# A change to a kernel

A Trainium2 kernel in raw Bass. Each change is traced through the code before it is run; then its result is given, and at the end why.

## The inputs

From the reference program:

~~~python
D_MODEL = 2048
BATCH = 1
SEQ = 256
DEPTH = 1
DEC_BATCH = 8
DEC_SEQ = 1
PAST_LEN = 2048
PAGE_SIZE = 128
N_META = 16
S5_WIDTH = D_MODEL // 2
S5_GROUP_CH = 16
S5_GROUPS = S5_WIDTH // S5_GROUP_CH
S5_STATE = 64
HG_WIDTH = D_MODEL - S5_WIDTH
HG_HEAD_DIM = 128
HG_HEADS = HG_WIDTH // HG_HEAD_DIM
HG_CHUNK = 64
IN_WIDTH = S5_WIDTH + 4 * HG_WIDTH
N_EXPERT_GROUPS = 4
EXPERTS_PER_GROUP = 8
N_EXPERTS = N_EXPERT_GROUPS * EXPERTS_PER_GROUP
EXPERT_TOP_K = 2
EXPERT_HIDDEN = D_MODEL // 4
EPS = 1e-6
kernel_name = "hymba_s5_hgrn2_hmoe_step"
~~~

The reference program's inputs, by name, type and shape:

~~~text
x_prompt: float32 [1, 256, 2048]
x_sample: float32 [8, 1, 2048]
state_s5_re: float32 [1, 8, 64, 64]
state_s5_im: float32 [1, 8, 64, 64]
state_hgrn: float32 [1, 8, 8, 128, 128]
meta_tokens: float32 [16, 2048]
norm_mix: float32 [1, 2048]
w_in: float32 [1, 2048, 5120]
s5_A_re: float32 [1, 64, 64]
s5_A_im: float32 [1, 64, 64]
s5_log_step: float32 [1, 64]
s5_B_re: float32 [1, 64, 64, 16]
s5_B_im: float32 [1, 64, 64, 16]
s5_C_re: float32 [1, 64, 16, 64]
s5_C_im: float32 [1, 64, 16, 64]
s5_D: float32 [1, 1024]
s5_w_glu: float32 [1, 1024, 1024]
s5_b_glu: float32 [1, 1024]
s5_out_gain: float32 [1, 1024]
hg_lb_logits: float32 [2, 1024]
hg_out_gain: float32 [1, 1024]
w_out: float32 [1, 2048, 2048]
norm_ffn: float32 [1, 2048]
w_coarse: float32 [1, 2048, 4]
b_coarse: float32 [1, 4]
w_fine: float32 [1, 2048, 32]
b_fine: float32 [1, 32]
w_gate: float32 [1, 32, 2048, 512]
w_up: float32 [1, 32, 2048, 512]
w_down: float32 [1, 32, 512, 2048]
norm_final: float32 [2048]
~~~

## The kernel

This version passes the check below. Parts that the changes do not touch are left out, as marked.

~~~python
import math
from contextlib import ExitStack
import concourse.bass as bass
from concourse import mybir
F32 = mybir.dt.float32
I32 = mybir.dt.int32
U32 = mybir.dt.uint32
U8 = mybir.dt.uint8
ALU = mybir.AluOpType
ACT = mybir.ActivationFunctionType
AX = mybir.AxisListType
P = 128
# ... lines 13 to 17 left out
BIG = 1024.0
# ... lines 19 to 30 left out
def hymba_step(nc, t):
    SEQ, D = t["x_prompt"].shape[1:]
    NS = t["x_sample"].shape[0]
    NM = t["meta_tokens"].shape[0]
# ... lines 35 to 40 stand in the diff
    N5 = W5 // P
    NJ = G5 * P5 // P
    HG = t["hg_out_gain"].shape[1]
    NH = HG // P
    NE, _, FH = t["w_gate"].shape[1:]
    NG = t["w_coarse"].shape[2]
    EG = NE // NG
    KF = FH // P
    CB = 256
    CAP = 64
# ... lines 51 to 54 left out
    with ctx:
        def sb(name, shape, dt=F32):
# ... lines 57 to 63 left out
        ident = sb("ident", [P, P])
        ones = sb("ones", [P, P])
        upper = sb("upper", [P, P])
        vecs = sb("vecs", [P, 80])
# ... lines 68 to 90 left out
        uT, gT = c(N5, T), c(NH, T)
        gT_at, x1_at = N5 * T, c.at
        qT, GT, kT = c(NH, T), c(NH, T), c(NH, T)
        xnT_at = c.at
        xnT = c(KD, T)
        tab_at = c.at
        turn_table = c(2, NJ, 33)
        rest_at = c.at
        c = Carver(arena, rest_at)
# ... lines 100 to 106 stand in the diff
        Braw, BP = [c(NJ, C5), c(NJ, C5)], [c(N5, P), c(N5, P)]
        Craw, CP = [c(N5, P5), c(N5, P5)], [c(N5, 2, P5), c(N5, 2, P5)]
# ... lines 109 to 127 left out
        vrow, h0row, r5 = c(P), c(2, 2, P), c(12, P)
        assert c.at <= x1_at
        xraw = Carver(arena, x1_at)(3, D)
# ... lines 131 to 133 left out
        BT, CT = [c(N5, P), c(N5, P)], [c(N5, P), c(N5, P)]
# ... lines 135 to 161 left out
        xgT = [c(KD, CAP), c(KD, CAP)]
        sg, up, hh = c(FH), c(FH), c(FH)
        hT = c(KF, CAP)
        lg, c8, e8, pick, f8 = c(3, NG + NE), c(3, 8), c(3, NG), c(3, NG, EG), c(3, EG)
        OH0, OH1, Mr = c(3, NE), c(3, NE), c(3, NE)
        assert c.at <= x1_at
# ... lines 168 to 174 stand in the diff
        bias36 = c(NG + NE)
        tid, valid, pgi, dv, w0, w1, grp, e0, e1 = (c(3) for _ in range(9))
        ohg = c(3, NG)
        iota32, slotid = c(NE), c(CAP)
# ... lines 179 to 186 left out
        idx_dst = [sb(f"idx_dst{i}", [CAP, 1], U32) for i in range(2)]
# ... lines 188 to 190 left out
        PB = [ctx.enter_context(nc.psum_tensor(f"bank{i}", [P, 512], F32)) for i in range(8)]
# ... lines 192 to 194 left out
        V_MIX, V_FFN, V_D, V_BGLU, V_G5, V_LB0, V_LB1, V_GH = 0, KD, 32, 40, 48, 56, 64, 72
        def sems(names):
            return [sem(n) for n in names.split()]
        x_loaded = [sem(f"x_loaded{i}") for i in range(3)]
        vec_loaded, s5_loaded, bc_loaded, wr_loaded = sems("vec_loaded s5_loaded bc_loaded wr_loaded")
        slot_loaded = [sem(f"slot_loaded{i}") for i in range(6)]
        pool_consts, dve_consts, act_step, dve_step, pool_step = sems("pool_consts dve_consts act_step dve_step pool_step")
        x_rms, xn_made, xt_done, xt_copied, vec_t, vec_copied = sems("x_rms xn_made xt_done xt_copied vec_t vec_copied")
        lb_in, lb_exp = sems("lb_in lb_exp")
        s5_exp_in, s5_exp, s5_sin_in, s5_sin, s5r_ready = sems("s5_exp_in s5_exp s5_sin_in s5_sin s5r_ready")
        par_t, par_copied, ang_ready, table_ready = sems("par_t par_copied ang_ready table_ready")
        mat_ready, mat_t, mat_copied = sems("mat_ready mat_t mat_copied")
        proj_done, proj_read, v_summed, g_done, g_read, silu_done = sems(
            "proj_done proj_read v_summed g_done g_read silu_done")
        bu_done, bu_read, turn_ready, turn_used = sems("bu_done bu_read turn_ready turn_used")
        h_ready, h_used, y_done, y5_ready, fin_copied = sems("h_ready h_used y_done y5_ready fin_copied")
        gelu_done, k_ready, lnf_done, G_ready = sems("gelu_done k_ready lnf_done G_ready")
        diff_ready, exp_ready, qk_ready, att_done, att_read = sems("diff_ready exp_ready qk_ready att_done att_read")
        kgt_done, kgt_copied, st_done, st_ready, o_done, o_copied = sems("kgt_done kgt_copied st_done st_ready o_done o_copied")
# ... lines 214 to 216 left out
        S0_decayed, v_stored, v_spread, S1_ready, os_done = sems("S0_decayed v_stored v_spread S1_ready os_done")
        os_copied, os_turned, samp_copied = sems("os_copied os_turned samp_copied")
        glu_done, glu_read, y5g_ready, sq_ready, ss_done, rt_ready, yT_ready = sems(
            "glu_done glu_read y5g_ready sq_ready ss_done rt_ready yT_ready")
        banks_clear, rstd_ready, spread_done, spread_read = sems("banks_clear rstd_ready spread_done spread_read")
        fin_t, fin_read, fin_stored = sems("fin_t fin_read fin_stored")
        x_again, out_done, x1_ready = sems("x_again out_done x1_ready")
        squares_ready, r_sum, r_rms, x1_stored, xt2_done, xt2_copied = sems(
# ... lines 225 to 232 stand in the diff
        moe_done, gfin_loaded, ysum_done, f_rms, out_ready, out_stored = sems(
            "moe_done gfin_loaded ysum_done f_rms out_ready out_stored")
        yrow_loaded = [sem(f"yrow_loaded{i}") for i in range(3)]
        ysum_pool, rstd_last, out_ready_pool = sems("ysum_pool rstd_last out_ready_pool")
        PART_AT = {"u": 0, "q": W5, "f": W5 + HG, "v": W5 + 2 * HG, "g": W5 + 3 * HG}
        NB = W5 // CB
        STEPS = [(part, m) for part in "ufqv" for m in range(NB)]
        NW, NO = len(STEPS), D // CB
# ... lines 241 to 250 left out
        for j in range(NJ):
            at = EIGHTHS * NB + j * EIGHTHS * (NW - NB) // NJ
            S5_TILES[divmod(at, EIGHTHS)] = j
# ... lines 254 to 259 stand in the diff
        CHUNKS = ((0, P), (P, P), (2 * P, LAST))
# ... lines 261 to 284 left out
        def _(sp):
            def load_gate_up(e, q):
                w = t["w_gate"] if q % 2 == 0 else t["w_up"]
                half = D // 2
                src = w[0][bass.ds(e, 1), (q // 2) * half:(q // 2 + 1) * half, :]
                sp.dma_start(slot(MOE_SLOT[q], KD // 2), src.rearrange("a (k p) n -> p (a k) n", p=P)) \
                    .then_inc(slot_loaded[MOE_SLOT[q]], 16)
            def load_down(e, s):
                half = FH // 2
                src = t["w_down"][0][bass.ds(e, 1), (s - 4) * half:(s - 3) * half, :]
                sp.dma_start(slot(s, KF // 2), src.rearrange("a (k p) n -> p (a k) n", p=P)) \
                    .then_inc(slot_loaded[s], 16)
            def pre_load(n):
# ... lines 298 to 305 left out
                if n < OUT_AT:
                    part, m = STEPS[n] if n < NW else HEAD_BLOCKS[n - NW][:2]
                    if part == "glu":
                        src = t["s5_w_glu"][0, :, m * 2 * CB:(m + 1) * 2 * CB]
                    else:
                        c0 = PART_AT[part] + m * CB
                        src = t["w_in"][0, :, c0:c0 + CB]
                else:
                    o = n - OUT_AT
# ... lines 315 to 323 stand in the diff
                if b >= 3:
                    sp.wait_ge(os_done, b - 2)
                    sp.wait_ge(S0_stored[b % 3], 16 * (b // 3))
                else:
                    sp.wait_ge(y5_ready, N5)
                    sp.wait_ge(v_summed, NB)
                sp.dma_start(S0[b % 3], t["state_hgrn"][0, b].rearrange("h k v -> k h v")).then_inc(S0_loaded[b % 3], 16)
            def spread_v(b):
                if b:
                    sp.wait_ge(S1_ready, b)
                sp.dma_start(vk, v_dram[b:b + 1, :].broadcast_to([P, HG])).then_inc(v_spread, 16)
            sp.wait_ge(v_summed, NB)
            sp.dma_start(v_dram, v_tok[LAST:TT[2], 2, :]).then_inc(v_stored, 16)
# ... lines 337 to 353 left out
            for tile in range(3):
                for at, rows in token_rows(tile):
                    sp.dma_start(x1[at:at + rows.shape[0], tile, :], rows).then_inc(x_again, 16)
# ... lines 357 to 377 left out
            for tile in range(3):
                sp.dma_start(x1_dram[tile * P:tile * P + TT[tile], :], x1[0:TT[tile], tile, :]).then_inc(x1_stored, 16)
            sp.wait_ge(logit_done, 1)
# ... lines 381 to 392 stand in the diff
                    sp.dma_start(y[0:P - NM, :], x1[NM:P, 0, :]).then_inc(out_stored, 16)
# ... lines 394 to 401 left out
            for b in range(2):
# ... lines 403 to 412 stand in the diff
            for z, name in enumerate(("state_s5_re", "state_s5_im")):
                src = t[name][0].rearrange("(h b) (j g) p -> h b j (g p)", g=2, h=2)
                for half in range(2):
                    act.dma_start(h0row[:, z, half, :], src[half].rearrange("b j n -> (b j) n")).then_inc(s5_loaded, 16)
            step = Chain(act, act_step)
            def token_rms(src, scratch, tile, signal):
                n = TT[tile]
                s = token_stats[0:n, tile:tile + 1]
                step.link(nc.scalar.activation(scratch[0:n, :], src[0:n, tile, :], ACT.Square, accum_out=s))
# ... lines 422 to 428 stand in the diff
                act.dma_start(Braw[z], t[bn][0].rearrange("(j g) p c -> (g p) j c", g=2)).then_inc(bc_loaded, 16)
                act.dma_start(Craw[z], t[cn][0].rearrange("(i g) c p -> (g c) i p", g=8)).then_inc(bc_loaded, 16)
            act.dma_start(bias36[:, 0:NG], t["b_coarse"].broadcast_to([P, NG])).then_inc(wr_loaded, 16)
            act.dma_start(bias36[:, NG:NG + NE], t["b_fine"].broadcast_to([P, NE])).then_inc(wr_loaded, 16)
# ... lines 433 to 441 left out
            def evac(n, b):
# ... lines 443 to 449 stand in the diff
                    ins = nc.scalar.activation(GT[:, i, :], bank[:, 0:T], ACT.Sigmoid)
                elif part == "q":
                    ins = nc.scalar.activation(qT[:, i, :], bank[:, 0:T], ACT.Copy, scale=float(P) ** -0.5)
                elif b == 0:
                    ins = nc.scalar.activation(v_tok[:, 0:2, m * CB:(m + 1) * CB],
                                               bank[:, 0:2 * CB].rearrange("p (a n) -> p a n", a=2), ACT.Copy)
# ... lines 456 to 460 left out
                ins.then_inc(proj_read, 1)
            def keep_last(j):
                act.wait_ge(h_ready, j + 1)
                nc.scalar.activation(fin[:, :, :, j], Hst[j % NHST][:, :, TP - 1:T], ACT.Copy).then_inc(fin_copied, 1)
            for n in range(NW):
# ... lines 466 to 469 left out
                if STEPS[n] == ("f", 0):
                    act.wait_ge(xt_done, 12)
# ... lines 472 to 482 left out
            act.wait_ge(y5_ready, N5)
            nc.scalar.activation(uT, uT, ACT.Gelu_apprx_tanh).then_inc(gelu_done, 1)
# ... lines 485 to 504 left out
            for h in range(NH):
                b = h % 2
                act.wait_ge(glu_done, h + 1)
                nc.scalar.activation(sgT[:, h, :], PB[2][:, 0:T], ACT.Sigmoid,
                                     bias=vecs[:, V_BGLU + h:V_BGLU + h + 1]).then_inc(glu_read, 1)
# ... lines 510 to 515 left out
                else:
                    act.wait_ge(g_read, NH)
                    nc.scalar.activation(gT, gT, ACT.Silu).then_inc(silu_done, 1)
                    for i in range(N5):
                        act.wait_ge(y5g_ready, i + 1)
                        nc.scalar.activation(sgT[:, i, :], uT[:, i, :], ACT.Square).then_inc(sq_ready, 1)
# ... lines 522 to 537 left out
            for z, (pn, sn) in enumerate((("s5_re_prompt", "s5_re_sample"), ("s5_im_prompt", "s5_im_sample"))):
                act.dma_start(t[pn][0, 0].rearrange("(j g) p -> j (g p)", g=2), fin_rows[0:NJ, z, 0, :]).then_inc(fin_stored, 16)
                rows = t[sn][0].rearrange("b (j g) p -> (b j) (g p)", g=2)
                act.dma_start(rows[0:2 * NJ], fin_rows[NJ:3 * NJ, z, 0, :]).then_inc(fin_stored, 16)
                act.dma_start(rows[2 * NJ:5 * NJ], fin_rows[0:3 * NJ, z, 1, :]).then_inc(fin_stored, 16)
                act.dma_start(rows[5 * NJ:8 * NJ], fin_rows[0:3 * NJ, z, 2, :]).then_inc(fin_stored, 16)
# ... lines 544 to 563 left out
            def round_act(R):
                with act.Fori(0, NE // 2) as i:
                    for b in range(2):
# ... lines 567 to 569 left out
                        nc.scalar.activation(sg[0:CAP, :], PB[b][0:CAP, :], ACT.Silu, scale=rcol[b][:, 0:1])
                        nc.scalar.activation(up[0:CAP, :], PB[b][CAP:P, :], ACT.Copy).then_inc(act_ready, 1)
                        act.wait_ge(down_done, x * 2 + 2)
                        act.wait_ge(rows_free, x + 1)
                        for cc in range(4):
                            ins = nc.scalar.activation(yout[b][0:CAP, cc * 512:(cc + 1) * 512],
# ... lines 576 to 582 stand in the diff
                s = token_stats[0:n, tile:tile + 1]
                step.link(nc.scalar.activation(ynorm[0:n, :], x1[0:n, tile, :], ACT.Square, accum_out=s))
                nc.scalar.activation(s, s, ACT.Sqrt, bias=eps_col[0:n, :], scale=1.0 / D).then_inc(f_rms, 1)
        @block.gpsimd
        def _(pool):
            def made(ins):
                ins.then_inc(pool_consts, 1)
            made(pool.memset(ident[:, :], 0.0))
# ... lines 591 to 623 left out
            for h in range(NH):
                b = h % 2
                if h == 1:
                    pool.wait_ge(h_ready, NJ)
# ... lines 628 to 640 left out
            pool.engine_nop().then_inc(rows_free, 1)
            pool.engine_nop().then_inc(rows_free, 1)
            pool.wait_ge(x1_stored, 48)
            last_token, last_row = pool.to_reg(T - 1), pool.to_reg(2 * T - 1)
            def gather(g, p):
                pool.wait_ge(idx_ready, g + 1)
# ... lines 647 to 650 left out
            def round_rows(R):
                if not is_first(R):
                    pool.wait_ge(tr_done, R * (NE + 1) + 1)
                gather(R * (NE + 1), 0)
                with pool.Fori(0, NE // 2) as i:
                    for b in range(2):
                        x = i * 2 + (R * NE + b)
                        g = i * 2 + (R * (NE + 1) + b + 1)
                        pool.wait_ge(tr_done, g)
# ... lines 660 to 666 left out
                        pool.sem_inc(rows_free, 1)
# ... lines 668 to 670 left out
            def add_rows(tile):
                n = TT[tile]
                pool.wait_ge(yrow_loaded[tile], 32)
                xt = x1[0:n, tile, cols]
                step.link(pool.tensor_tensor(xt, xt, yrow[2 * tile][0:n, cols], ALU.add))
                pool.tensor_tensor(xt, xt, yrow[2 * tile + 1][0:n, cols], ALU.add).then_inc(ysum_pool, 1)
            def norm_rows(i, tile):
                n = TT[tile]
                pool.wait_ge(rstd_last, i + 1)
                xt = x1[0:n, tile, cols]
                step.link(pool.tensor_tensor(xt, xt, gfin[0:n, cols], ALU.mult))
# ... lines 682 to 712 stand in the diff
                    ins = pe.matmul(bank[at:at + TT[2], 0:CB], lhs[k][:, 2 * P:T], w[:, k, :], start=(k < 4), stop=(k >= KD - 4),
                                    tile_position=(0, at))
                return ins
            def project(n, eighth_work):
                part, _ = STEPS[n]
                s = n % PRE_SLOTS
                w = slot(s, KD)
                pe.wait_ge(slot_loaded[s], 16 * (n // PRE_SLOTS + 1))
                if n == 0:
# ... lines 722 to 730 stand in the diff
                                if k % 4 == 0:
                                    eighth_work(tile * 4 + k // 4)
                                ins = pe.matmul(bank[:, tile * CB:(tile + 1) * CB], xnT[:, k, tile * P:(tile + 1) * P],
                                                w[:, k, :], start=(k == 0), stop=(k == KD - 1))
                    elif part == "v":
                        ins = last_tile(bank, [xnT[:, k] for k in range(KD)], w)
                    else:
                        for k in range(KD):
                            if k % 4 == 0:
                                eighth_work(b * 4 + k // 4)
# ... lines 741 to 766 stand in the diff
                    pe.wait_ge(s5r_ready, 1)
                    pe.wait_ge(vec_copied, 1)
                    for q, row in enumerate((3, 5, 8, 9, 6, 7)):
                        ins = pe.transpose(PB[7][:, P + q * NJ:P + (q + 1) * NJ], r5[0:NJ, row, :], ident[0:NJ, 0:NJ])
# ... lines 771 to 776 left out
                else:
                    pe.wait_ge(mat_ready, n)
                    pe.wait_ge(par_copied, 2)
                    for z in range(2):
                        for q in range(2):
                            bank = PB[4 + 2 * z + q]
                            if n == 2:
                                pe.wait_ge(mat_copied, 2 * z + q + 1)
                            for a in range(4):
                                i = 4 * q + a
                                src = BP[z][:, i, :] if n == 1 else CP[z][:, i].rearrange("p a b -> p (a b)")
                                ins = pe.transpose(bank[:, a * P:(a + 1) * P], src, ident[:, :])
                            ins.then_inc(mat_t, 1)
            for n in range(NW):
                def between(q):
                    if (n, q) in PARAMETERS_AT:
# ... lines 793 to 803 stand in the diff
                if ks[0] == 0:
# ... lines 805 to 807 left out
                for k in ks:
                    ins = pe.matmul(PB[2][:, 0:T], slot(s, KD)[:, k, (i % 2) * P:(i % 2 + 1) * P], xnT[:, k, :],
                                    start=(k == 0), stop=(k == KD - 1))
                if ks[-1] == KD - 1:
                    ins.then_inc(g_done, 1)
            def sum_y5(i):
                pe.wait_ge(sq_ready, i + 1)
                ins = pe.matmul(PB[2][:, 0:T], ones[:, :], sgT[:, i, :], start=(i == 0), stop=(i == N5 - 1))
                if i == N5 - 1:
                    ins.then_inc(ss_done, 1)
            def sum_head(h):
                pe.wait_ge(o_copied, h + 1)
                pe.wait_ge(kgt_copied, NH)
                ins = pe.matmul(PB[7][0:NH, 0:TP], one_of_eight[:, NH - 1 - h:2 * NH - 1 - h], qT[:, h, 0:TP],
# ... lines 822 to 830 stand in the diff
            pe.wait_ge(v_summed, NB)
            for h in range(NH):
                b = h % 2
                cols = slice(h * P, (h + 1) * P)
# ... lines 835 to 849 left out
                for l in range(8):
# ... lines 851 to 853 left out
                    bank = PB[4 + l % 2]
# ... lines 855 to 888 left out
                for half in range(2):
                    for a in range(4):
                        ins = pe.matmul(PB[half][32 * a:32 * a + NS, 0:P], q_own[:, 4 * half + a, h, :],
                                        S0[h % 3][:, 4 * half + a, :], start=(h == 0), stop=(h == NS - 1),
                                        tile_position=(0, 32 * a))
# ... lines 894 to 897 left out
            for hd in range(NH):
                half, a = hd // 4, hd % 4
                rows = slice(32 * a, 32 * a + NS)
# ... lines 901 to 908 left out
            pe.wait_ge(sq_ready, N5 + 1)
# ... lines 910 to 933 left out
            def logits_of(o):
                for kk in range(2):
# ... lines 936 to 939 left out
                    ins = pe.matmul(PB[6][64 * kk:64 * kk + NG + NE, 0:T], wr[:, k, :], xn2T[:, k, :], start=(k < 2), stop=(k >= KD - 2),
                                    tile_position=(0, 64 * kk))
                if o == NO - 1:
                    ins.then_inc(part_logits, 1)
            for o in range(NO):
# ... lines 945 to 947 left out
                for b in range(2):
                    unit = 2 * o + b
# ... lines 950 to 953 left out
                    if unit >= 4:
                        pe.wait_ge(x1_ready, unit - 3)
# ... lines 956 to 980 left out
            pe.nop().then_inc(tr_done, 1)
            def list_of(g, e):
                pe.wait_ge(oh_ready, g + 1)
# ... lines 984 to 986 left out
                ins.then_inc(list_done, 1)
            def turn_64(out, rows, waits):
                eye = ident[0:CAP, 0:CAP]
                return pe.matmul(out, rows, eye, start=True, stop=True) if waits else pe.transpose(out, rows, eye)
            def transpose_rows(p):
                for k in range(KD):
                    ins = turn_64(PB[4 + k // 8][:, (k % 8) * CAP:(k % 8 + 1) * CAP], xg[p][0:CAP, k * P:(k + 1) * P], k == 0)
                ins.then_inc(tr_done, 1)
            def round_pe(R):
# ... lines 996 to 1002 stand in the diff
                transpose_rows(0)
                with pe.Fori(0, NE // 2) as i:
# ... lines 1005 to 1011 stand in the diff
                            sg_, su_ = MOE_SLOT[2 * half], MOE_SLOT[2 * half + 1]
                            pe.wait_ge(slot_loaded[sg_], x * 16 + 16 * (FILLS[sg_] + 1))
                            pe.wait_ge(slot_loaded[su_], x * 16 + 16 * (FILLS[su_] + 1))
                            for k in range(KD // 2):
                                kk = half * (KD // 2) + k
                                for at, s in ((0, sg_), (CAP, su_)):
                                    ins = pe.matmul(PB[b][at:at + CAP, :], xgT[b][:, kk, :], slot(s, KD // 2)[:, k, :],
                                                    start=(kk == 0), stop=(kk == KD - 1))
# ... lines 1020 to 1043 left out
        def _(dve):
            step = Chain(dve, dve_step)
            TS, TTo, STT = nc.vector.tensor_scalar, nc.vector.tensor_tensor, nc.vector.scalar_tensor_tensor
            nc.vector.memset(ones[:, :], 1.0)
# ... lines 1048 to 1073 stand in the diff
            TTo(lb_tmp[:, 1, :], vecs[:, V_LB1:V_LB1 + 8], lb_tmp[:, 2, :], ALU.subtract).then_inc(lb_in, 1)
            R = [r5[0:NJ, q, :] for q in range(12)]
            two = [r.rearrange("p (a b) -> p a b", a=2) for r in R]
            stepc = R[2][:, 2:4].unsqueeze(2).broadcast_to([NJ, 2, P5])
# ... lines 1078 to 1089 left out
            TS(R[5], R[5], PI_BELOW, -PI_BELOW, ALU.min, ALU.max).then_inc(s5_sin_in, 1)
# ... lines 1091 to 1154 left out
            TS(ang_sin, ang_sin, 0.5, -0.5, ALU.min, ALU.max).then_inc(ang_ready, 1)
# ... lines 1156 to 1158 left out
            TS(ang_cos, ang_cos, 0.5, -0.5, ALU.min, ALU.max).then_inc(ang_ready, 1)
            fr, fi = (sc5[:, q, :].unsqueeze(2).broadcast_to([P, NJ, C5]) for q in (4, 5))
            for z in range(2):
# ... lines 1162 to 1165 left out
                for g in range(2):
                    rows = slice(64 * g, 64 * g + 64)
# ... lines 1168 to 1181 left out
            def make_k(h):
                dve.wait_ge(proj_read, 4 * NB)
                step.link(TS(GT[:, h, :], GT[:, h, :], one_minus_lb[:, h:h + 1], lb[:, h:h + 1], ALU.mult, ALU.add))
                step.add(nc.vector.tensor_copy(fs[:, h, :], GT[:, h, TP:T]))
                TS(kT[:, h, :], GT[:, h, :], -1.0, 1.0, ALU.mult, ALU.add).then_inc(k_ready, 1)
# ... lines 1187 to 1192 left out
            def add_v_parts(n):
                m = STEPS[n][1]
                dve.wait_ge(proj_read, 2 * n + 2)
                v = v_part[0:TT[2]]
                step.link(TTo(v[:, 0:2, :], v[:, 0:2, :], v[:, 2:4, :], ALU.add))
                TTo(v_tok[0:TT[2], 2, m * CB:(m + 1) * CB], v[:, 0, :], v[:, 1, :], ALU.add).then_inc(v_summed, 1)
# ... lines 1199 to 1210 stand in the diff
                step.add(TTo(M1[:, 0], re[:, 0:TP], cos, ALU.mult))
                step.add(TTo(M1[:, 1], im[:, 0:TP], cos, ALU.mult))
                step.add(TTo(M2[:, 0], im[:, 0:TP], sin, ALU.mult))
                step.add(TTo(M2[:, 1], re[:, 0:TP], sin, ALU.mult))
                step.add(TTo(hst[:, 0, TP:T], re[:, TP:T], Zs[:, 0, :, j], ALU.add))
                TTo(hst[:, 1, TP:T], im[:, TP:T], Zs[:, 1, :, j], ALU.add).then_inc(bu_read, 1)
# ... lines 1217 to 1219 left out
                for z in range(2):
                    step.add(nc.vector.tensor_tensor_scan(Gs[:, z], sc5[:, 0, j:j + 1].broadcast_to([P, TP]), Wt[:, z], 0.0,
# ... lines 1222 to 1226 left out
                step.add(TTo(M2[:, 1], Gs[:, 0], sin, ALU.mult))
                step.settle()
# ... lines 1229 to 1235 stand in the diff
                    make_k(j - F_TILE)
                if j >= G_TILE:
# ... lines 1238 to 1241 left out
            add_v_parts(NW - 1)
            dve.wait_ge(proj_read, 2 * NW)
# ... lines 1244 to 1246 left out
            dve.wait_ge(y5_ready, N5)
# ... lines 1248 to 1258 left out
            for h in range(NH):
# ... lines 1260 to 1273 left out
                for l in range(8):
# ... lines 1275 to 1278 left out
                    bank = PB[4 + l % 2]
# ... lines 1280 to 1286 left out
                    if h == NH - 1:
                        dve.wait_ge(glu_read, NH)
                        TTo(uT[:, l, :], uT[:, l, :], sgT[:, l, :], ALU.mult).then_inc(y5g_ready, 1)
# ... lines 1290 to 1334 left out
            def copy_block(o):
                for kk in range(2):
                    k = 2 * o + kk
                    dve.wait_ge(xt2_done, k + 1)
                    TS(xn2T[:, k, :], PB[4 + kk][:, 0:T], vecs[:, V_FFN + k:V_FFN + k + 1], None, ALU.mult).then_inc(xt2_copied, 1)
            for o in range(NO):
                for b in range(2):
                    unit = 2 * o + b
                    if b == 1 and o >= 1:
                        copy_block(o - 1)
                    dve.wait_ge(out_done, unit + 1)
# ... lines 1346 to 1379 left out
            TTo(e8, lg[:, :, 0:NG], gmax[:, :, 0:1].broadcast_to([P, 3, NG]), ALU.subtract).then_inc(sm_in, 1)
# ... lines 1381 to 1440 left out
            def places(e):
                TTo(oh[:, :, :], rankm[:, :, bass.ds(e, 1)].broadcast_to([P, 3, CAP]),
                    slotid.unsqueeze(1).broadcast_to([P, 3, CAP]), ALU.is_equal).then_inc(oh_ready, 1)
# ... lines 1444 to 1452 stand in the diff
                    ins = TTo(xgT[p][:, 8 * q:8 * q + 8, :], PB[4 + q][:, :].rearrange("p (a n) -> p a n", a=8),
                              vecs[:, V_FFN + 8 * q:V_FFN + 8 * q + 8].unsqueeze(2).broadcast_to([P, 8, CAP]), ALU.mult)
                ins.then_inc(xgT_ready, 1)
            def round_dve(R):
                g0 = R * (NE + 1)
                if not is_first(R):
                    dve.wait_ge(list_done, g0)
                    TS(rankm, rankm, -float(CAP), None, ALU.add).then_inc(lists_ready, 1)
                    dve.wait_ge(lists_ready, R + 1)
# ... lines 1462 to 1467 stand in the diff
                        x = i * 2 + (R * NE + b)
# ... lines 1469 to 1478 stand in the diff
            run_rounds(dve, round_dve)
            dve.wait_ge(moe_done, 1)
            dve.wait_ge(gfin_loaded, 16)
            cols = slice(0, V_COLS)
            def add_rows(tile):
                n = TT[tile]
                dve.wait_ge(yrow_loaded[tile], 32)
                xt = x1[0:n, tile, cols]
                step.link(TTo(xt, xt, yrow[2 * tile][0:n, cols], ALU.add))
                TTo(xt, xt, yrow[2 * tile + 1][0:n, cols], ALU.add).then_inc(ysum_done, 1)
            def norm_rows(i, tile):
                n = TT[tile]
                dve.wait_ge(f_rms, i + 1)
                r = token_stats[0:n, 3 + tile:4 + tile]
                nc.vector.reciprocal(r, token_stats[0:n, tile:tile + 1]).then_inc(rstd_last, 1)
# ... lines 1494 to 1505 stand in the diff
        'w_fine', 'b_fine', 'w_gate', 'w_up', 'w_down', 'norm_final']
# ... lines 1507 to 1524 left out
    for name, shape in zip(_OUTS, shapes):
# ... lines 1526 to 1529 left out
~~~

## The check

Each version is built for the chip and then run in the instruction-level simulator with its race detector on. The run must end, and the outputs must be finite and agree with the reference within bounds. A version can fail by a data race, a semaphore race, a deadlock, NaN or inf, wrong values, a read of memory that it has not written, or a refusal by the build. The simulator fills memory that was never written with NaN and refuses most reads of bytes that still belong to an earlier tile.

## Change 1, to the kernel above

~~~diff
--- before.py
+++ after.py
@@ -35,6 +35,7 @@
     TP = NM + SEQ
     T = TP + NS
     TT = [P, P, T - 2 * P]
+    TILE_ORDER = (2, 0, 1)
     KD = D // P
     G5, P5, C5 = t["s5_B_re"].shape[1:]
     W5 = G5 * C5
@@ -100,7 +101,7 @@
         turn = [c(2, TP), c(2, TP)]
         turn_tmp = [c(2, TP), c(2, TP)]
         M1, M2, Wt, Gs = c(2, TP), c(2, TP), c(2, TP), c(2, TP)
-        NHST = 3
+        NHST = 5
         Hst = [c(2, T) for _ in range(NHST)]
         assert c.at <= rest_at + 7168
         c = Carver(arena, rest_at)
@@ -168,7 +169,6 @@
         yrow = [ring[:, i // 2, (i % 2) * D:(i % 2 + 1) * D] for i in range(6)]
         gfin = Carver(arena, xnT_at + 3 * CAP)(D)
         ynorm = Carver(arena, tab_at)(D)
-        LAST_ORDER = (2, 0, 1)
         V_COLS = D - 640
         route = sb("route", [P, 707])
         c = Carver(route, 0)
@@ -225,8 +225,8 @@
             "squares_ready r_sum r_rms x1_stored xt2_done xt2_copied")
         part_logits, logitsT_ready, logit_done, sm_in, sm_exp, route_ready, rank_done, lists_ready = sems(
             "part_logits logitsT_ready logit_done sm_in sm_exp route_ready rank_done lists_ready")
-        oh_ready, list_done, idx_ready, tr_done, xgT_ready, wait_carried = sems(
-            "oh_ready list_done idx_ready tr_done xgT_ready wait_carried")
+        oh_ready, list_done, idx_ready, dst_ready, tr_done, xgT_ready, wait_carried = sems(
+            "oh_ready list_done idx_ready dst_ready tr_done xgT_ready wait_carried")
         gathered, scattered = ([sem(f"{n}{i}") for i in range(2)] for n in ("gathered", "scattered"))
         gate_up_done, act_ready, h_made, hT_done, hT_ready, down_done, rows_ready, rows_free = sems(
             "gate_up_done act_ready h_made hT_done hT_ready down_done rows_ready rows_free")
@@ -254,6 +254,8 @@
         STEP_OF = {j: n for (n, _), j in S5_TILES.items()}
         assert len(S5_TILES) == NJ
         PARAMETERS_AT = [(NB - 2, 0), (NB - 1, 0), (NB - 1, 4)]
+        PROJ_BANKS = 3
+        BU_BANKS = ((4, 5), (7, 3))
         def half_tiles(n, b):
             per_half = EIGHTHS if STEPS[n][0] == "v" else EIGHTHS // 2
             return [S5_TILES[n, q] for q in range(b * per_half, min((b + 1) * per_half, EIGHTHS)) if (n, q) in S5_TILES]
@@ -315,9 +317,16 @@
                     src = t["w_out"][0, :, o * CB:(o + 1) * CB]
                 sp.dma_start(slot(n % PRE_SLOTS, src.shape[0] // P), src.rearrange("(k p) n -> p k n", p=P)) \
                     .then_inc(slot_loaded[n % PRE_SLOTS], 16)
-            for tile in range(3):
+            def load_vectors():
+                for name, at in (("norm_mix", V_MIX), ("norm_ffn", V_FFN), ("s5_D", V_D), ("s5_b_glu", V_BGLU),
+                                 ("s5_out_gain", V_G5), ("hg_lb_logits", V_LB0), ("hg_out_gain", V_GH)):
+                    rows = t[name].rearrange("a (k p) -> (a k) p", p=P)
+                    sp.dma_start(vrow[at:at + rows.shape[0], :], rows).then_inc(vec_loaded, 16)
+            for tile in TILE_ORDER:
                 for at, rows in token_rows(tile):
                     sp.dma_start(xraw[at:at + rows.shape[0], tile, :], rows).then_inc(x_loaded[tile], 16)
+                if tile == TILE_ORDER[0]:
+                    load_vectors()
             for n in range(NW + PRE_SLOTS):
                 pre_load(n)
             def load_S0(b):
@@ -381,12 +390,12 @@
             sp.dma_start(gfin, t["norm_final"].rearrange("(a n) -> a n", a=1).broadcast_to([P, D])).then_inc(gfin_loaded, 16)
             run_rounds(sp, round_loads)
             sp.wait_ge(moe_done, 1)
-            for tile in LAST_ORDER:
+            for tile in TILE_ORDER:
                 for j in range(2):
                     r0 = j * T + tile * P
                     sp.dma_start(yrow[2 * tile + j][0:TT[tile], :], y_dram[r0:r0 + TT[tile], :]).then_inc(yrow_loaded[tile], 16)
             y = t["y_prompt"][0]
-            for i, tile in enumerate(LAST_ORDER):
+            for i, tile in enumerate(TILE_ORDER):
                 sp.wait_ge(out_ready, i + 1)
                 sp.wait_ge(out_ready_pool, i + 1)
                 if tile == 0:
@@ -403,10 +412,6 @@
                 sp.wait_ge(st_stored[b], 16 * NH // 2)
         @block.scalar
         def _(act):
-            for name, at in (("norm_mix", V_MIX), ("norm_ffn", V_FFN), ("s5_D", V_D), ("s5_b_glu", V_BGLU),
-                             ("s5_out_gain", V_G5), ("hg_lb_logits", V_LB0), ("hg_out_gain", V_GH)):
-                rows = t[name].rearrange("a (k p) -> (a k) p", p=P)
-                act.dma_start(vrow[at:at + rows.shape[0], :], rows).then_inc(vec_loaded, 16)
             act.dma_start(r5[0:NJ, 0, :], t["s5_A_re"].rearrange("a (j g) p -> (a j) (g p)", g=2)).then_inc(s5_loaded, 16)
             act.dma_start(r5[0:NJ, 1, :], t["s5_A_im"].rearrange("a (j g) p -> (a j) (g p)", g=2)).then_inc(s5_loaded, 16)
             act.dma_start(r5[0:NJ, 2, 0:2], t["s5_log_step"].rearrange("a (j g) -> (a j) g", g=2)).then_inc(s5_loaded, 16)
@@ -422,7 +427,7 @@
                 nc.scalar.activation(s, s, ACT.Sqrt, bias=eps_col[0:n, :], scale=1.0 / D).then_inc(signal, 1)
             act.wait_ge(dve_consts, 1)
             nc.scalar.activation(token_stats[:, 7:8], eps_col[:, :], ACT.Sqrt)
-            for tile in range(3):
+            for tile in TILE_ORDER:
                 act.wait_ge(x_loaded[tile], 16 * len(token_rows(tile)))
                 token_rms(xraw, xsq, tile, x_rms)
             for z, (bn, cn) in enumerate((("s5_B_re", "s5_C_re"), ("s5_B_im", "s5_C_im"))):
@@ -443,7 +448,7 @@
                 part, m = STEPS[n]
                 unit = 2 * n + b
                 act.wait_ge(proj_done, unit + 1)
-                bank, i = PB[unit % 4], 2 * m + b
+                bank, i = PB[unit % PROJ_BANKS], 2 * m + b
                 if part == "u":
                     ins = nc.scalar.activation(uT[:, i, :], bank[:, 0:T], ACT.Copy)
                 elif part == "f":
@@ -576,7 +581,7 @@
                                                        PB[2 + cc // 2][(cc % 2) * CAP:(cc % 2 + 1) * CAP, :], ACT.Copy)
                         ins.then_inc(rows_ready, 1)
             run_rounds(act, round_act)
-            for i, tile in enumerate(LAST_ORDER):
+            for i, tile in enumerate(TILE_ORDER):
                 n = TT[tile]
                 act.wait_ge(ysum_done, i + 1)
                 act.wait_ge(ysum_pool, i + 1)
@@ -682,31 +687,28 @@
                 pool.tensor_tensor(xt, xt, token_stats[0:n, 3 + tile:4 + tile].broadcast_to([n, D - V_COLS]), ALU.mult) \
                     .then_inc(out_ready_pool, 1)
             pool.wait_ge(gfin_loaded, 16)
-            add_rows(LAST_ORDER[0])
-            add_rows(LAST_ORDER[1])
-            norm_rows(0, LAST_ORDER[0])
-            add_rows(LAST_ORDER[2])
-            norm_rows(1, LAST_ORDER[1])
-            norm_rows(2, LAST_ORDER[2])
+            add_rows(TILE_ORDER[0])
+            add_rows(TILE_ORDER[1])
+            norm_rows(0, TILE_ORDER[0])
+            add_rows(TILE_ORDER[2])
+            norm_rows(1, TILE_ORDER[1])
+            norm_rows(2, TILE_ORDER[2])
         @block.tensor
         def _(pe):
             pe.wait_ge(pool_consts, 4)
             pe.wait_ge(vec_loaded, 16 * 7)
             pe.transpose(PB[7][:, 0:80], vrow[0:80, :], ident[0:80, 0:80]).then_inc(vec_t, 1)
-            def transpose_tokens(src, ready, done, copied):
-                for tile in range(3):
-                    n = TT[tile]
-                    pe.wait_ge(ready, tile + 1)
-                    for q in range(KD // 4):
-                        unit = tile * (KD // 4) + q
-                        if unit >= 4:
-                            pe.wait_ge(copied, unit - 3)
-                        for a in range(4):
-                            k = 4 * q + a
-                            ins = pe.transpose(PB[unit % 4][:, a * P:a * P + n], src[0:n, tile, k * P:(k + 1) * P],
-                                               ident[0:n, 0:n])
-                        ins.then_inc(done, 1)
-            transpose_tokens(xraw, xn_made, xt_done, xt_copied)
+            for i, tile in enumerate(TILE_ORDER):
+                n = TT[tile]
+                pe.wait_ge(xn_made, i + 1)
+                for q in range(KD // 4):
+                    unit = i * (KD // 4) + q
+                    if unit >= 4:
+                        pe.wait_ge(xt_copied, unit - 3)
+                    for a in range(4):
+                        k = 4 * q + a
+                        ins = pe.transpose(PB[unit % 4][:, a * P:a * P + n], xraw[0:n, tile, k * P:(k + 1) * P], ident[0:n, 0:n])
+                    ins.then_inc(xt_done, 1)
             def last_tile(bank, lhs, w):
                 for k in range(KD):
                     at = 32 * (k % 4)
@@ -722,9 +724,9 @@
                     pe.wait_ge(xt_copied, 12)
                 for b in range(2):
                     unit = 2 * n + b
-                    if unit >= 4:
-                        pe.wait_ge(proj_read, unit - 3)
-                    bank = PB[unit % 4]
+                    if unit >= PROJ_BANKS:
+                        pe.wait_ge(proj_read, unit - PROJ_BANKS + 1)
+                    bank = PB[unit % PROJ_BANKS]
                     if part == "v" and b == 0:
                         for tile in range(2):
                             for k in range(KD):
@@ -741,26 +743,28 @@
                             ins = pe.matmul(bank[:, 0:T], w[:, k, b * P:(b + 1) * P], xnT[:, k, :],
                                             start=(k == 0), stop=(k == KD - 1))
                     ins.then_inc(proj_done, 1)
-            def bu(j):
-                i, a = j // 4, j % 4
-                rows = slice(32 * a, 32 * a + 32)
+            def bu_pair(j):
+                i = j // 4
                 if j % 4 == 0:
                     pe.wait_ge(proj_read, i + 1)
-                if j >= 1:
+                if j >= 2:
                     pe.wait_ge(bu_read, j)
                 else:
                     pe.wait_ge(mat_copied, 8)
                 for z in range(2):
-                    ins = pe.matmul(PB[4 + z][:, 0:T], BT[z][rows, i, :], uT[rows, i, :], start=True, stop=True)
-                ins.then_inc(bu_done, 1)
-            def y_of(j):
-                i, a = j // 4, j % 4
-                pe.wait_ge(h_ready, j + 1)
-                if a == 0 and i >= 1:
+                    for jj in (j, j + 1):
+                        rows = slice(32 * (jj % 4), 32 * (jj % 4) + 32)
+                        ins = pe.matmul(PB[BU_BANKS[jj % 2][z]][:, 0:T], BT[z][rows, i, :], uT[rows, i, :], start=True, stop=True)
+                        if z == 1:
+                            ins.then_inc(bu_done, 1)
+            def y_of(i):
+                pe.wait_ge(h_ready, 4 * i + 4)
+                if i >= 1:
                     pe.wait_ge(y5_ready, i)
                 for z in range(2):
-                    ins = pe.matmul(PB[6][32 * a:32 * a + 32, 0:T], CT[z][:, i, 32 * a:32 * a + 32], Hst[j % NHST][:, z, :],
-                                    start=(z == 0), stop=(z == 1))
+                    for a in range(4):
+                        ins = pe.matmul(PB[6][32 * a:32 * a + 32, 0:T], CT[z][:, i, 32 * a:32 * a + 32], Hst[(4 * i + a) % NHST][:, z, :],
+                                        start=(z == 0), stop=(z == 1), tile_position=(0, 32 * a))
                 ins.then_inc(h_used, 1)
             def parameters(n):
                 if n == 0:
@@ -793,11 +797,11 @@
                         parameters(PARAMETERS_AT.index((n, q)))
                     if (n, q) in S5_TILES:
                         j = S5_TILES[n, q]
-                        bu(j)
-                        if j >= 2:
-                            y_of(j - 2)
+                        if j % 2 == 0:
+                            bu_pair(j)
+                        if j % 4 == 1 and j > 1:
+                            y_of(j // 4 - 1)
                 project(n, between)
-            y_of(NJ - 2)
             def project_g(i, ks):
                 n = G_BLOCK[i // 2]
                 s = n % PRE_SLOTS
@@ -822,9 +826,9 @@
                                 start=(h == 0), stop=(h == NH - 1))
                 if h == NH - 1:
                     ins.then_inc(ss_done, 1)
-            pe.wait_ge(proj_read, 2 * NW - 1)
+            pe.wait_ge(proj_read, 2 * NW - 2)
             project_g(0, range(4))
-            y_of(NJ - 1)
+            y_of(N5 - 1)
             project_g(0, range(4, KD))
             pe.wait_ge(proj_read, 2 * NW)
             pe.wait_ge(y5_ready, N5)
@@ -996,7 +1000,7 @@
                 if is_first(R):
                     pe.wait_ge(lists_ready, 1)
                 else:
-                    pe.wait_ge(idx_ready, R * (NE + 1))
+                    pe.wait_ge(dst_ready, R * (NE + 1))
                     pe.wait_ge(xgT_ready, R * (NE + 1))
                 list_of(R * (NE + 1), 0)
                 pe.wait_ge(gathered[0], R * (16 * 17) + 16)
@@ -1005,7 +1009,7 @@
                     for b in range(2):
                         x = i * 2 + (R * NE + b)
                         g = i * 2 + (R * (NE + 1) + b + 1)
-                        pe.wait_ge(idx_ready, g)
+                        pe.wait_ge(dst_ready, g)
                         list_of(g, i * 2 + (b + 1))
                         pe.wait_ge(xgT_ready, g)
                         for half in range(2):
@@ -1048,26 +1052,24 @@
             nc.vector.memset(one_of_eight[:, :], 0.0)
             nc.vector.memset(square_sums[:, :, :], 0.0)
             nc.vector.memset(eps_col[:, :], EPS).then_inc(dve_consts, 1)
-            for tile in range(3):
+            for i, tile in enumerate(TILE_ORDER):
                 n = TT[tile]
-                dve.wait_ge(x_rms, tile + 1)
+                dve.wait_ge(x_rms, i + 1)
                 r = token_stats[0:n, 3 + tile:4 + tile]
                 step.link(nc.vector.reciprocal(r, token_stats[0:n, tile:tile + 1]))
                 TS(xraw[0:n, tile, :], xraw[0:n, tile, :], r, None, ALU.mult).then_inc(xn_made, 1)
             dve.wait_ge(vec_t, 1)
             nc.vector.tensor_copy(vecs[:, :], PB[7][:, 0:80]).then_inc(vec_copied, 1)
             dve.wait_ge(vec_copied, 1)
-            def copy_transposed(dst, gain, done, copied):
-                for tile in range(3):
-                    n = TT[tile]
-                    for q in range(KD // 4):
-                        unit = tile * (KD // 4) + q
-                        dve.wait_ge(done, unit + 1)
-                        TTo(dst[:, 4 * q:4 * q + 4, tile * P:tile * P + n],
-                            PB[unit % 4][:, :].rearrange("p (a n) -> p a n", a=4)[:, :, 0:n],
-                            vecs[:, gain + 4 * q:gain + 4 * q + 4].unsqueeze(2).broadcast_to([P, 4, n]), ALU.mult) \
-                            .then_inc(copied, 1)
-            copy_transposed(xnT, V_MIX, xt_done, xt_copied)
+            for i, tile in enumerate(TILE_ORDER):
+                n = TT[tile]
+                for q in range(KD // 4):
+                    unit = i * (KD // 4) + q
+                    dve.wait_ge(xt_done, unit + 1)
+                    TTo(xnT[:, 4 * q:4 * q + 4, tile * P:tile * P + n],
+                        PB[unit % 4][:, :].rearrange("p (a n) -> p a n", a=4)[:, :, 0:n],
+                        vecs[:, V_MIX + 4 * q:V_MIX + 4 * q + 4].unsqueeze(2).broadcast_to([P, 4, n]), ALU.mult) \
+                        .then_inc(xt_copied, 1)
             nc.vector.memset(one_of_eight[:, NH - 1:NH], 1.0)
             step.link(TTo(lb_tmp[:, 2, :], vecs[:, V_LB0:V_LB0 + 8], vecs[:, V_LB1:V_LB1 + 8], ALU.max))
             TTo(lb_tmp[:, 0, :], vecs[:, V_LB0:V_LB0 + 8], lb_tmp[:, 2, :], ALU.subtract)
@@ -1199,12 +1201,12 @@
             for j in range(NJ):
                 b = j % 2
                 hst = Hst[j % NHST]
-                re, im = PB[4], PB[5]
+                re, im = (PB[q] for q in BU_BANKS[b])
                 cos, sin = turn[b][:, 0], turn[b][:, 1]
                 dve.wait_ge(bu_done, j + 1)
                 dve.wait_ge(turn_ready, j + 1)
                 if j >= NHST:
-                    dve.wait_ge(h_used, j - NHST + 1)
+                    dve.wait_ge(h_used, (j - NHST) // 4 + 1)
                     dve.wait_ge(fin_copied, j - NHST + 1)
                 if j >= 1:
                     dve.wait_ge(h_ready, j)
@@ -1229,7 +1231,7 @@
                 TTo(hst[:, 0, 0:TP], M1[:, 0], M2[:, 0], ALU.subtract).then_inc(turn_used, 1)
                 TTo(hst[:, 1, 0:TP], M1[:, 1], M2[:, 1], ALU.add).then_inc(h_ready, 1)
                 for i in ((j - 5) // 4,) if j % 4 == 1 and j > 1 else (N5 - 1,) if j == NJ - 1 else ():
-                    dve.wait_ge(h_used, 4 * i + 4)
+                    dve.wait_ge(h_used, i + 1)
                     STT(uT[:, i, :], uT[:, i, :], vecs[:, V_D + i:V_D + i + 1], PB[6][:, 0:T], ALU.mult, ALU.add) \
                         .then_inc(y5_ready, 1)
                 if F_TILE <= j < F_TILE + NH:
@@ -1444,9 +1446,10 @@
             def indices(g, p):
                 dve.wait_ge(list_done, g + 1)
                 TS(idx_tok[p][:, :], PB[7][0:CAP, 0:1], BIG, None, ALU.add)
-                TS(idx_dst[p][:, :], PB[7][0:CAP, 1:2], BIG, None, ALU.add)
                 nc.vector.tensor_copy(rcol[p][:, :], PB[7][0:CAP, 3:4])
                 nc.vector.tensor_copy(gcol[p][:, :], PB[7][0:CAP, 2:3]).then_inc(idx_ready, 1)
+            def destinations(p):
+                TS(idx_dst[p][:, :], PB[7][0:CAP, 1:2], BIG, None, ALU.add).then_inc(dst_ready, 1)
             def rows_in(g, p):
                 dve.wait_ge(tr_done, g + 2)
                 for q in range(2):
@@ -1462,6 +1465,7 @@
                     dve.wait_ge(rows_free, R * NE + 2)
                 places(0)
                 indices(g0, 0)
+                destinations(0)
                 rows_in(g0, 0)
                 with dve.Fori(0, NE // 2) as i:
                     for b in range(2):
@@ -1469,10 +1473,11 @@
                         g = i * 2 + (R * (NE + 1) + b + 1)
                         dve.wait_ge(list_done, g)
                         places(i * 2 + (b + 1))
-                        dve.wait_ge(rows_free, x + 2)
                         indices(g, 1 - b)
                         dve.wait_ge(act_ready, x + 1)
                         STT(hh[0:CAP, :], sg[0:CAP, :], gcol[b][:, 0:1], up[0:CAP, :], ALU.mult, ALU.mult).then_inc(h_made, 1)
+                        dve.wait_ge(rows_free, x + 2)
+                        destinations(1 - b)
                         dve.wait_ge(hT_done, x + 1)
                         nc.vector.tensor_copy(hT, PB[6][:, 0:KF * CAP].rearrange("p (a n) -> p a n", a=KF)).then_inc(hT_ready, 1)
                         rows_in(g, 1 - b)
@@ -1494,12 +1499,12 @@
                 dve.wait_ge(rstd_last, i + 1)
                 xt = x1[0:n, tile, cols]
                 STT(xt, xt, r, gfin[0:n, cols], ALU.mult, ALU.mult).then_inc(out_ready, 1)
-            add_rows(LAST_ORDER[0])
-            add_rows(LAST_ORDER[1])
-            norm_rows(0, LAST_ORDER[0])
-            add_rows(LAST_ORDER[2])
-            norm_rows(1, LAST_ORDER[1])
-            norm_rows(2, LAST_ORDER[2])
+            add_rows(TILE_ORDER[0])
+            add_rows(TILE_ORDER[1])
+            norm_rows(0, TILE_ORDER[0])
+            add_rows(TILE_ORDER[2])
+            norm_rows(1, TILE_ORDER[1])
+            norm_rows(2, TILE_ORDER[2])
 _INS = ['x_prompt', 'x_sample', 'state_s5_re', 'state_s5_im', 'state_hgrn', 'meta_tokens', 'norm_mix', 'w_in',
         's5_A_re', 's5_A_im', 's5_log_step', 's5_B_re', 's5_B_im', 's5_C_re', 's5_C_im', 's5_D', 's5_w_glu',
         's5_b_glu', 's5_out_gain', 'hg_lb_logits', 'hg_out_gain', 'w_out', 'norm_ffn', 'w_coarse', 'b_coarse',
~~~

### Trace

**Step 1. Hunks in order.**
- TILE_ORDER = (2, 0, 1) replaces LAST_ORDER.
- NHST goes from 3 to 5, which grows Hst in the arena.
- A semaphore dst_ready is added.
- PROJ_BANKS = 3 and BU_BANKS ((4,5),(7,3)) reassign PSUM banks.
- SP now loads vrow, and x tiles in the new order; ACT loses those vector loads.
- ACT's token_rms order and evac bank change.
- The tail loops are renamed.
- PE: the token transposes are inlined in the new order, and project waits change.
- bu becomes bu_pair and y_of works per group of four, so h_used counts groups. The wait after the loop becomes 2*NW - 2.
- round_pe waits on dst_ready.
- DVE: new tile order, new BU banks, h_used counts changed, and indices split into indices and destinations.

**Step 2. Space for Hst.** TP = 272, T = 280. From rest_at: turn takes 1088 floats, turn_tmp 1088, M1 to Gs 2176, together 4352. Hst takes 5 × 560 = 2800. The sum is 7152, or 28608 bytes, against the asserted 7168, or 28672 bytes. The assert holds with 64 bytes left.

**Step 3. What lies under Hst[3] and Hst[4]?** They cover offsets 6032 to 7152. The second Carver also begins at rest_at; Braw, BP, Craw and CP take 1024 + 2048 + 1024 + 2048 = 6144. CP ends inside Hst[3]. PE reads CP in parameters(2), and the first bu_pair waits `pe.wait_ge(mat_copied, 8)`. DVE writes Hst[3] only after bu_done reaches 4, so CP is dead. What sits from 6144 to 7168 is in left-out lines, as are the later overlays; nothing printed places a live buffer there.

**Step 4. Prologue.** Can vrow be incomplete? SP issues seven loads, 16 each, and PE waits `16 * 7`. Rows 0-15, 16-31, 32-39, 40-47, 48-55, 56-71 and 72-79 cover all 80. SP meets no printed wait before them.

Tile 2 first: ACT waits x_loaded[2] at 16 times its own row lists, then increments x_rms to 1. DVE waits x_rms ≥ i + 1 with i = 0 and scales xraw[0:24, 2]. PE waits xn_made ≥ 1 and fills units 0-3 in banks 0-3. At i = 1 (tile 0), unit 4 waits xt_copied ≥ 1. At the last unit, 11, it waits xt_copied ≥ 8. DVE uses the same i * 4 + q and writes columns from tile * P, so the order matches on all three engines. Total xt_done is still 12, which ACT's f wait needs.

**Step 5. Projection banks.** NB = 4 and NW = 16, so there are 32 units. Unit 3 takes bank 0 and waits proj_read ≥ 1, unit 0's evacuation. Unit 17 takes bank 2 and waits ≥ 15, so unit 14, also bank 2, is read. Unit 31 takes bank 1 and waits ≥ 29, unit 28. ACT picks `PB[unit % PROJ_BANKS]` as well. After the loop project_g uses PB[2]; its last unit is 29, so proj_read ≥ 30 = 2*NW - 2 is exact. Units 30 and 31 sit in banks 0 and 1.

**Step 6. Banks 3 and 7 for bu.** Bank 3 last held a token transpose; project(0) waits xt_copied 12 before. Bank 7 held the vector, parameter and matrix transposes; par_copied 2 gates the matrices and mat_copied 8 gates bu. No printed projection uses bank 3 now.

bu_pair(0) writes 4, 7, 5, 3 in turn, incrementing bu_done at 5 and at 3. bu_done = 1 therefore means j = 0's banks 4 and 5 are written; bu_done = 2 adds 7 and 3, and DVE picks (7,3) for b = 1. The TensorE page of the Trainium skill says matmuls start and complete in program order, so the counts are sound. Adjacent matmuls use different row tiles but different banks, so the row-tile collision in the PSUM page does not arise. bu_pair(14) waits bu_read ≥ 14, all of tiles 0 to 13. The last pair, 30, waits 30.

**Step 7. y_of with interleaved groups.** Do the four start flags clear each other? Each writes partitions 32a to 32a+31 of PB[6]. The PSUM page of the Trainium skill says `first_mm` clears only the bank in the quadrants written, so groups in separate quadrants are independent. CT gives M = 32 and tile_position (0, 32a) agrees with the output's start. z = 1 adds in each quadrant.

**Step 8. Hst reuse and deadlock.** Tiles fall at eighth 32 + 3j. PE issues y_of(0) at j = 5, requiring h_ready 4. Slots 0-3 are read. DVE at j = 5 rewrites slot 0 and waits h_used ≥ 1. At j = 9 it waits (9-5)//4 + 1 = 2, rewriting slot 4, used by j = 4 in group 1. y_of(1) is issued at tile 9 and needs h_ready 8 and y5_ready 1; the latter comes from DVE's j = 5. So each DVE tile depends only on PE tiles at or before it.

At j = 29, y_of(6) gives h_used 7, which the slot wait and STT need. At j = 31 the slot wait is 7, h_ready becomes 32, PE runs y_of(7), and STT waits h_used 8. That closes without a cycle. The fin_copied wait, j - 4, is consistent with five slots. ACT's placement of keep_last and DVE's add_v_parts calls is left out; the one-bank-tighter projection cannot be tested against them in print.

**Step 9. Split of indices.** Dropping the rows_free wait from rcol, gcol and idx_tok raises the question of late readers. At iteration x, buffer 1-b last served expert x-1. ACT's Silu with rcol finished before act_ready x, which DVE awaited in iteration x-1. gcol is read by DVE's own earlier STT. The gather using idx_tok completed before PE's transposes, and DVE's rows_in awaited tr_done. All three have ordered readers.

idx_dst keeps `dve.wait_ge(rows_free, x + 2)`.

**Step 10. Is idx_dst visible to the scatter?** Pool's gather wait on idx_ready no longer covers it. PE, however, waits `dst_ready, g` before expert x's gate and up. Then act_ready, h_made, the down product and ACT's rows_ready follow. The scatter's own wait is left out; rows_ready exists for it, and carries the order. PE's next list overwrites PB[7] only after dst_ready g. First trip: count 1, g = 1; last in round 0: g = 32 after 32 calls; the next round waits 33, and 33 calls occurred.

Does the moved rows_free wait close a cycle? It needs expert x-1's scatter, whose down product precedes x's h_made. idx_ready is now earlier. No cycle appears.

**Step 11. Weighing.** No printed line yields a fault. The riskiest new access is bu writing bank 3 and bank 7, closed by `pe.wait_ge(xt_copied, 12)`, `pe.wait_ge(mat_copied, 8)` and bu_read. The residue is the hidden overlays of Hst[3] and Hst[4] and any unseen wait on h_used. The forecast is a pass.

Verdict before the run: it passes the check (chance of passing: 83 in 100).

### Result

The version passed the check.

## Why change 1 passed

A near version failed with a semaphore race:

~~~text
SemaphoreRace: Pool (I-1424) increments semaphore 233:rows_free from 2 to 3 and is not ordered after DVE (I-6276)'s wait for it >= 2, which can be met by Pool (I-1392) (incremented it to 2) and also by this update: on hardware the wait may pass after either.
~~~

From that version to this one:

~~~diff
--- before.py
+++ after.py
@@ -1477,8 +1477,8 @@
                         dve.wait_ge(act_ready, x + 1)
                         STT(hh[0:CAP, :], sg[0:CAP, :], gcol[b][:, 0:1], up[0:CAP, :], ALU.mult, ALU.mult).then_inc(h_made, 1)
+                        dve.wait_ge(rows_free, x + 2)
+                        destinations(1 - b)
                         dve.wait_ge(hT_done, x + 1)
                         nc.vector.tensor_copy(hT, PB[6][:, 0:KF * CAP].rearrange("p (a n) -> p a n", a=KF)).then_inc(hT_ready, 1)
-                        dve.wait_ge(rows_free, x + 2)
-                        destinations(1 - b)
                         rows_in(g, 1 - b)
             run_rounds(dve, round_dve)
~~~

The fragile place is the new position of `dve.wait_ge(rows_free, x + 2)`. Pool's increment past that value must be ordered after this wait or after the increments that it counts. In this version it precedes `.then_inc(hT_ready, 1)` of the same expert. By the printed names, PE's down product needs hT, ACT raises `rows_ready` after `down_done`, and Pool's `pool.sem_inc(rows_free, 1)` for that expert follows (PE's and Pool's waits there are left out, so this chain is likely). The increment to x + 3 is then ordered after the wait.

In the near version the wait stood after hT_ready. For expert 0 it asks for 2. The message has I-1392 raise the count to 2 (likely the second `engine_nop`) and I-1424 raise it to 3 (likely the first `sem_inc`), with the latter not ordered after the wait. Nothing then held expert 0's down product, rows and scatter behind DVE's wait.

The earlier kernel was protected likewise: its wait came before `indices`, ahead of hT_ready.

The rule behind the message: an update that could also meet a wait must be ordered after it or after the increments that the wait counted. What a chip would do with the near version is not run.

The trace in hindsight. The forecast was right. The bank steps 5 and 6, the grouped accumulation in step 7 and the slot counts in step 8 hold on recount, and the data orders in steps 9 and 10 fit the printed lines.

The gap is in steps 9 and 10: the moved rows_free wait was tested for a late reader and a cycle, not for a later increment that could also meet it. The line that settles this, the hT_ready increment after the wait, was not named.

Steps 3, 8 and 10 admit left-out overlays, call placements and Pool's scatter wait. The pass leaves the simulator finding no fault in those places on its run.

To carry over. When a semaphore wait is moved among a consumer's instructions, find the signal that leads to the counter's next increment and check that the wait still precedes it, or that the increment is ordered after those the wait counts, besides checking for reuse hazards and cycles.
